# A change to a kernel

A Trainium2 kernel in raw Bass. Each change is traced through the code before it is run; then its result is given, and at the end why.

## The inputs

From the reference program:

~~~python
D_MODEL = 1024
BATCH = 1
SEQ = 256
DEPTH = 2
CHUNK = 64
N_MIXERS = 2
LRU_WIDTH = D_MODEL
LRU_BLOCKS = 8
LRU_BLOCK = LRU_WIDTH // LRU_BLOCKS
CONV_WIDTH = 4
LRU_C = 8.0
FOX_HEADS = 16
FOX_HEAD_DIM = D_MODEL // FOX_HEADS
Q_BLOCK = 2 * CHUNK
D_FF = 7 * D_MODEL // 2
N_EXPERTS = 8
TOP_K = 2
RMS_EPS = 1e-6
N_LRU = (DEPTH + 1) // 2
N_FOX = DEPTH // 2
N_DENSE = (DEPTH + 1) // 2
N_MOE = DEPTH // 2
kernel_name = "hybrid_rglru_fox_moe_trunk"
_drawn_inputs = setup_inputs
def setup_inputs(seed: int = 0) -> dict:
    key = jax.random.key(seed)
    ks = jax.random.split(key, 24)
    f32 = jnp.float32
    nrm = lambda k, shape, s: jax.random.normal(k, shape, f32) * s
    D = D_MODEL
    u = jax.random.uniform(ks[8], (N_LRU, LRU_WIDTH), f32, minval=0.9, maxval=0.999)
    a0 = u ** (1.0 / LRU_C)
    log_lambda = jnp.log(a0) - jnp.log1p(-a0)
    return {
        "x": nrm(ks[0], (BATCH, SEQ, D), 1.0),
        "norm_mix": 1.0 + nrm(ks[1], (DEPTH, D), 0.01),
        "norm_ffn": 1.0 + nrm(ks[2], (DEPTH, D), 0.01),
        "lru_w_in": nrm(ks[3], (N_LRU, D, 2 * LRU_WIDTH), D ** -0.5),
        "lru_conv_w": nrm(ks[4], (N_LRU, CONV_WIDTH, LRU_WIDTH), CONV_WIDTH ** -0.5),
        "lru_conv_b": nrm(ks[5], (N_LRU, LRU_WIDTH), 0.01),
        "lru_w_a": nrm(ks[6], (N_LRU, LRU_BLOCKS, LRU_BLOCK, LRU_BLOCK), LRU_BLOCK ** -0.5),
        "lru_b_a": nrm(ks[7], (N_LRU, LRU_WIDTH), 0.01),
        "lru_w_x": nrm(ks[9], (N_LRU, LRU_BLOCKS, LRU_BLOCK, LRU_BLOCK), LRU_BLOCK ** -0.5),
        "lru_b_x": nrm(ks[10], (N_LRU, LRU_WIDTH), 0.01),
        "lru_log_lambda": log_lambda,
        "lru_w_out": nrm(ks[11], (N_LRU, LRU_WIDTH, D), LRU_WIDTH ** -0.5),
        "fox_w_in": nrm(ks[12], (N_FOX, D, 4 * D + FOX_HEADS), D ** -0.5),
        "fox_b_f": jax.random.uniform(ks[13], (N_FOX, FOX_HEADS), f32, minval=1.0, maxval=6.0),
        "fox_q_gain": 1.0 + nrm(ks[14], (N_FOX, FOX_HEAD_DIM), 0.01),
        "fox_k_gain": 1.0 + nrm(ks[15], (N_FOX, FOX_HEAD_DIM), 0.01),
        "fox_w_out": nrm(ks[16], (N_FOX, D, D), D ** -0.5),
        "ffn_w_gate": nrm(ks[17], (N_DENSE, D, D_FF), D ** -0.5),
        "ffn_w_up": nrm(ks[18], (N_DENSE, D, D_FF), D ** -0.5),
        "ffn_w_down": nrm(ks[19], (N_DENSE, D_FF, D), D_FF ** -0.5),
        "moe_router": nrm(ks[20], (N_MOE, D, N_EXPERTS), D ** -0.5),
        "moe_w_gate": nrm(ks[21], (N_MOE, N_EXPERTS, D, D_FF), D ** -0.5),
        "moe_w_up": nrm(ks[22], (N_MOE, N_EXPERTS, D, D_FF), D ** -0.5),
        "moe_w_down": nrm(ks[23], (N_MOE, N_EXPERTS, D_FF, D), D_FF ** -0.5),
    }
def setup_inputs(seed=0):
    import zlib
    import numpy as np
    out = dict(_drawn_inputs(seed))
    spreads = {}
    factors = {'lru_b_a': 8.0, 'lru_b_x': 4.031, 'fox_q_gain': 4.012, 'fox_k_gain': 4.042}
    for name, (base, spread) in spreads.items():
        noise = np.random.default_rng([zlib.crc32(name.encode()), seed]).standard_normal(out[name].shape)
        drawn = base * np.exp(spread * noise) if base else spread * noise
        out[name] = __import__('jax').numpy.asarray(drawn.astype(out[name].dtype))
    for name, factor in factors.items():
        out[name] = (out[name] * factor).astype(out[name].dtype)
    return out
~~~

## The kernel

This version passes the check below. Parts that the changes do not touch are left out, as marked.

~~~python
from contextlib import ExitStack
import concourse.bass as bass
from concourse import mybir
P = 128
D = 1024
KT = D // P
T = 256
TT = T // P
F = 3584
CW = 512
UK = 4
FC = F // CW
H = 16
HD = D // H
E = 8
CONV = 4
LRU_C = 8.0
EPS = 1e-6
NEG = -1e30
BIG = 3e38
HR = 4
LR = 3
RR = 6
FFN_UNITS = FC * 6
N_IN = 8
N_FFN = N_IN + 4
N_FOX = N_FFN + FFN_UNITS
N_FOXOUT = N_FOX + 16
N_MOE = N_FOXOUT + 4
PAIR_UNITS = 2 * FFN_UNITS
RING, SPLIT, RUN = 10, 3, 2
SKIP = 14
TURNS = (PAIR_UNITS + PAIR_UNITS // SKIP) // RING
assert TURNS * RING == PAIR_UNITS + PAIR_UNITS // SKIP and FFN_UNITS % SPLIT == 0
F32 = mybir.dt.float32
F32R = mybir.dt.float32r
I32 = mybir.dt.int32
ALU = mybir.AluOpType
ACT = mybir.ActivationFunctionType
AX_X = mybir.AxisListType.X
def base(c):
    return 0 if c == 0 else 4 + 6 * (c - 1)
def down(c):
    return base(c + 1) + 4 if c < FC - 1 else FFN_UNITS - 2
PAIRS = 4
PAIR_W = [2 * CW, 2 * CW, 2 * CW, CW]
PAIR_U = [w // CW * 2 for w in PAIR_W]
def turns(steps, jobs=(1, 0)):
    for b in range(0, len(steps), RUN):
        for job in jobs:
            for n in steps[b:b + RUN]:
                yield job, n
def pair_table(opening=False):
    units, place = [], {}
    def stage(kind, p, steps, jobs=(1, 0)):
        width = D if kind == "D" else PAIR_W[p]
        tiles = UK * CW // width
        row, col = (p * 2 * UK, 0) if kind == "D" else (0, p * 2 * CW)
        for job, n in turns(steps, jobs):
            place[kind, job, p, n] = len(units)
            units.append((job, "GUD".index(kind), row + n * tiles, col, width))
    for p in range(PAIRS):
        steps = range(PAIR_U[p])
        if p == 0 and opening:
            for kind, job, few in OPENING_STEPS:
                stage(kind, p, few, (job,))
            continue
        stage("G", p, steps)
        if p:
            stage("D", p - 1, range(0, 2))
        stage("U", p, steps)
        if p:
            stage("D", p - 1, range(2, PAIR_U[p - 1]))
    stage("D", PAIRS - 1, range(PAIR_U[PAIRS - 1]), (0, 1))
    assert len(units) == PAIR_UNITS == len(place)
    return units, place
OPENING_STEPS = (("G", 0, range(4)), ("G", 1, range(2)), ("U", 0, range(4)), ("G", 1, range(2, 4)),
                 ("U", 1, range(4)))
TABLE, PLACE = pair_table()
# ... lines 80 to 85 stand in the diff
def slot(i):
    return PLACES[(i + i // SKIP) % RING]
LANDED = [sum(slot(j) == slot(i) for j in range(i + 1)) for i in range(PAIR_UNITS)]
PER_SLOT = [sum(slot(i) == s for i in range(PAIR_UNITS)) for s in range(RING)]
def last_in_slot(i):
    return max(j for j in range(i - PAIR_UNITS, i) if slot(j % PAIR_UNITS) == slot(i))
class Group:
    def __init__(self, i, ahead=0, opening=False):
        self.i, self.ahead, self.m0 = i, ahead, N_MOE + ahead * PAIR_UNITS
        self.table, self.place, self.heavy = (TABLE_0, PLACE_0, HEAVY_0) if opening else (TABLE, PLACE, HEAVY)
    def units(self, n):
        return at(self.m0 + n, PAIR_UNITS, self.i)
    def nth(self, n, per=1):
        return at(per * self.ahead + n, per, self.i)
    def twice(self, n):
        return at(2 * self.ahead + n, 2, self.i)
    def col(self, later=0):
        return at(2 * (self.ahead + later), 2, self.i)
    def unit(self, kind, job, p, n):
        return self.place[kind, job, p, n % PAIR_U[p]]
    def landed(self, i):
        per = PER_SLOT[slot(i)]
        return at(16 * (LANDED[i] + self.ahead * per), 16 * per, self.i)
    def split(self, n):
        return at(N_MOE + self.ahead * FFN_UNITS + n, FFN_UNITS, self.i)
def freed(group, q):
    return (HEAVY[q - SPLIT] - PAIR_UNITS if q < SPLIT else group.heavy[q - SPLIT]) + 1
def last_dense(place):
    turn, of = (place, RR) if place < RR else (place - RR, LR) if place < RR + LR else (0, HR)
    return max(n for n in range(N_MOE) if n % of == turn)
HEAVY_DONE = PLACE["D", 0, PAIRS - 1, PAIR_U[PAIRS - 1] - 1] + 1
OPENING, SECOND = Group(0, 0, True), Group(0, 1)
AHEAD = [i for i in HEAVY_0 if i < RING]
BOTH = E // 2
LOOPS, LOOPS_MAX = BOTH - 3, E - 3
NC = 2 * E
def hybrid_trunk(nc, x, norm_mix, norm_ffn, lru_w_in, lru_conv_w, lru_conv_b, lru_w_a, lru_b_a, lru_w_x, lru_b_x,
                 lru_log_lambda, lru_w_out, fox_w_in, fox_b_f, fox_q_gain, fox_k_gain, fox_w_out, ffn_w_gate,
                 ffn_w_up, ffn_w_down, moe_router, moe_w_gate, moe_w_up, moe_w_down, out):
    with ExitStack() as ctx:
        def sem(name):
            return ctx.enter_context(nc.semaphore(name))
        def sb(name, shape, dt=F32, where=None):
            return (where or ctx).enter_context(nc.sbuf_tensor(name, shape, dt))
        ps = ctx.enter_context(nc.psum_tensor("ps", [P, 8, CW], F32))
        with ExitStack() as w3:
            ring = sb("ring", [P, RING, UK * CW], where=w3)
        with ExitStack() as w4:
            lows = sb("lows", [P, RING, UK * CW], F32R, where=w4)
        raw = sb("raw", [P, RR, UK * CW])
        wlo = sb("wlo", [P, LR, UK * CW], F32R)
        whi = sb("whi", [P, HR, UK * CW], F32R)
        X = sb("X", [P, TT, D])
        with ExitStack() as r3:
            rows3 = sb("rows3", [P, 3 * D], where=r3)
        with ExitStack() as l3:
            yl_hi, yl_lo = (sb(s, [P, CW], F32R, where=l3) for s in ("yl_hi", "yl_lo"))
            sb("yl_gap", [P, D], where=l3)
            xl = sb("xl", [P, KT, HD], where=l3)
        sb("rows3_home", [P, 3 * D])
        xn = rows3[:, 0:TT * D].rearrange("p (t d) -> p t d", t=TT)
        junk = rows3[:, TT * D:]
        hT_hi = sb("hT_hi", [P, KT, T], F32R)
        hT_lo = sb("hT_lo", [P, KT, T], F32R)
        ident = sb("ident", [P, P])
        ident_r = sb("ident_r", [P, P], F32R)
# ... lines 152 to 154 left out
        mask_r = sb("mask_r", [P, T], F32R)
        head_row = sb("head_row", [P, H], F32R)
# ... lines 157 to 173 left out
        nFT = sb("nFT", [P, T], F32R)
# ... lines 175 to 198 left out
        with ExitStack() as a3:
            oT_hi = sb("oT_hi", [P, KT, T], F32R, where=a3)
            oT_lo = sb("oT_lo", [P, KT, T], F32R, where=a3)
            qT = sb("qT", [P, KT, T], where=a3)
            kT = sb("kT", [P, KT, T], where=a3)
# ... lines 204 to 206 left out
        with ExitStack() as a4:
# ... lines 208 to 220 left out
            aTl = sb("aTl", [P, 2, 2 * UK, HD], where=a4)
# ... lines 222 to 238 left out
        def light_T_bank(p):
            return ps[:, 3, 0:PAIR_W[p] // 2].rearrange("p (a g s) -> p a g s", g=2, s=HD)
# ... lines 241 to 251 left out
        par_T, xn_T, gate_r, gate_i, f_mm, f_cum, f_T, qk_T, scored, probs_T, pv_done, o_T, routed, slotted = (
            sem(s) for s in ("par_T", "xn_T", "gate_r", "gate_i", "f_mm", "f_cum", "f_T", "qk_T", "scored",
# ... lines 254 to 278 left out
        def unit_of(w, rows, col):
            return w[rows * P:(rows + UK) * P, col * CW:(col + 1) * CW].rearrange("(k p) n -> p k n", p=P)
# ... lines 281 to 291 left out
        def front_units():
            for col in (2, 3, 0, 1):
                for rows in (0, UK):
                    yield lru_w_in[0], rows, col
            for rows in (0, UK):
                for col in (0, 1):
                    yield lru_w_out[0], rows, col
            yield from swiglu_units(ffn_w_gate[0], ffn_w_up[0], ffn_w_down[0])
            for col in (0, 1, 2, 3, 4, 6, 5, 7):
                for rows in (0, UK):
                    yield fox_w_in[0], rows, col
            for rows in (0, UK):
                for col in (0, 1):
                    yield fox_w_out[0], rows, col
# ... lines 306 to 314 left out
        def _(sp):
# ... lines 316 to 319 left out
            for n, (w, rows, col) in enumerate(front_units()):
# ... lines 321 to 324 left out
                sp.dma_start(raw[:, n % RR].rearrange("p (k n) -> p k n", k=UK), unit_of(w, rows, col)
# ... lines 326 to 329 left out
            def pair_loads(group):
                experts = [slice(FIRST, FIRST + 1) if group is OPENING else None, None]
                for i in range(PAIR_UNITS):
                    job = group.table[i][0]
                    if group is OPENING and i in AHEAD:
                        continue
# ... lines 336 to 338 left out
                    if group is not OPENING or last_in_slot(i) >= 0:
                        sp.wait_ge(used, group.units(last_in_slot(i) + 1))
# ... lines 341 to 349 left out
            for i in AHEAD:
# ... lines 351 to 355 left out
                load(OPENING, i, slice(FIRST, FIRST + 1))
# ... lines 357 to 373 left out
        def _(pool):
# ... lines 375 to 388 left out
            pool.memset(nFT[:].bitcast(F32), 0.0).then_inc(consts, 1)
# ... lines 390 to 398 left out
            for half in range(2):
                for i, g in enumerate((fox_q_gain, fox_k_gain)):
                    pool.dma_start(qkg[half * HD:(half + 1) * HD, i:i + 1], g.rearrange("a d -> d a")
# ... lines 402 to 404 left out
            for cc in range(4):
# ... lines 406 to 408 left out
                pool.tensor_tensor(ssq[:, 2].rearrange("p (t h) -> p t h", t=TT),
                                   ssq[:, 2].rearrange("p (t h) -> p t h", t=TT),
                                   rstd[:, 4:6].unsqueeze(2).to_broadcast([P, TT, 8]), ALU.mult).then_inc(pow_done, 1)
# ... lines 412 to 415 left out
        def _(act):
            nxt = [1]
            def hi_to(n, group=None):
# ... lines 419 to 427 left out
                while nxt[0] < FFN_UNITS and group.heavy[nxt[0]] <= n:
                    q, i = nxt[0], group.heavy[nxt[0]]
                    act.wait_ge(arrived[slot(i)], group.landed(i))
                    act.wait_ge(used, N_MOE if group is OPENING and q < SPLIT else group.units(freed(group, q)))
# ... lines 432 to 471 left out
            def gates(ch):
                for ready, done, dst, half, bank0 in ((gate_r, sig_r, rg, 0, 4), (gate_i, sig_i, gi, KT, 6)):
                    for i in range(4):
                        c = 4 * ch + i
                        act.wait_ge(ready, 2 * (c // 2) + 2)
                        nc.scalar.activation(dst[:, c], ps[:, bank0 + i // 2, (i % 2) * T:(i % 2 + 1) * T],
# ... lines 478 to 539 left out
            for cc in range(5):
# ... lines 541 to 554 left out
                if 1 <= cc <= 4:
                    q = cc - 1
                    dst = (qT if q < 2 else kT)[:, 4 * (q % 2):4 * (q % 2) + 4]
                    act.wait_ge(qk_T, q + 1)
                    act.wait_ge(qkg_done, 1)
                    nc.scalar.activation(dst.rearrange("p c t -> p (c t)"),
# ... lines 561 to 566 left out
                if cc == 2:
                    act.wait_ge(f_T, 1)
                    nc.scalar.activation(nFT[0:H, :], ps[0:H, 0, 0:T], ACT.Copy).then_inc(fT_hi_done, 1)
# ... lines 570 to 651 left out
            def gathered_hi(group):
                act.wait_ge(m_gat, group.nth(1, 2))
                nc.scalar.activation(xg_hi[:], pair_view()[:, :, 0:P], ACT.Copy)
                nc.scalar.activation(xl[:], pair_view()[:, :, P:P + HD], ACT.Copy).then_inc(m_xh, 1)
# ... lines 656 to 663 left out
            def silu(group, p):
                act.wait_ge(used, group.units(group.unit("G", 0, p, -1) + 1))
# ... lines 666 to 671 left out
            def light_silu(group, p):
                n = PAIR_W[p] // 2
                act.wait_ge(used, group.units(group.unit("G", 1, p, -1) + 1))
# ... lines 675 to 697 left out
            def pair(group, following):
# ... lines 699 to 701 left out
                else:
                    nxt[0] = 1
                    y_to_hi(0, group.units(HEAVY_DONE - PAIR_UNITS), group.nth(0))
                    hi_to(4, group)
                    y_to_hi(1, group.units(0), group.nth(0))
# ... lines 707 to 743 left out
            y_to_hi(0, last.units(HEAVY_DONE), last.nth(1))
            y_to_hi(1, last.units(PAIR_UNITS), last.nth(1))
        @block.tensor
        def _(pe):
            mm = nc.tensor.matmul
            def tokens_unit(m, b, src, k0, tiles, dst, first, last, steps=range(UK), between=None):
                pe.wait_ge(lo_done, at(m, FFN_UNITS, b))
                for k in steps:
                    for t in range(tiles):
                        hi, lo = src(k0 + k, t)
                        mm(dst(t), hi, whi[:, m % HR, k * CW:(k + 1) * CW], start=first and k == 0, stop=False)
                        mm(dst(t), hi, wlo[:, m % LR, k * CW:(k + 1) * CW], start=False, stop=False)
                        ins = mm(dst(t), lo, whi[:, m % HR, k * CW:(k + 1) * CW], start=False, stop=last and k == UK - 1)
# ... lines 757 to 760 left out
            def landed_unit(bank):
                pe.wait_ge(landed[0], 16)
                for c in range(4):
                    dst = ps[:, bank + c // 2, (c % 2) * T:(c % 2 + 1) * T]
                    for k in range(UK):
                        if c == 0:
                            pe.wait_ge(h_f_done, k + 1)
                        ins = mm(dst, raw[:, 0, k * CW + c * P:k * CW + (c + 1) * P], h_f[:, k],
                                 start=k == 0 and c % 2 == 0, stop=False, skip_group_check=True)
                ins.then_inc(used, 1)
            def weights_unit(m, bank, half, columns=range(4)):
                pe.wait_ge(lo_done, m)
                for c in columns:
                    dst = ps[:, bank + c // 2, (c % 2) * T:(c % 2 + 1) * T]
                    for k in range(UK):
                        kk = half * UK + k
                        wh, wl = (w[:, m % n, k * CW + c * P:k * CW + (c + 1) * P] for w, n in ((whi, HR), (wlo, LR)))
                        mm(dst, wh, hT_hi[:, kk], start=half == 0 and k == 0 and c % 2 == 0, stop=False,
                           skip_group_check=True)
                        mm(dst, wh, hT_lo[:, kk], start=False, stop=False, skip_group_check=True)
                        ins = mm(dst, wl, hT_hi[:, kk], start=False, stop=half == 1 and k == UK - 1,
                                 skip_group_check=True)
                if c == 3:
                    ins.then_inc(used, 1)
            def transposes(src, done, banks=(0, 1, 2, 3), k0=0):
                for n, bank in enumerate(banks):
# ... lines 787 to 803 left out
            for t, done in enumerate((xn_done, xn_act)):
# ... lines 805 to 810 left out
            def lru_gates(ch):
                for g, (bank0, done, read) in enumerate(((4, gate_r, sig_r), (6, gate_i, sig_i))):
                    for i in range(4):
# ... lines 814 to 818 left out
                        mm(ps[:, bank0 + i // 2, (i % 2) * T:(i % 2 + 1) * T], wax[:, g, c], xc[:, c],
                           start=i % 2 == 0, stop=True, skip_group_check=True).then_inc(done, 1)
# ... lines 821 to 863 left out
            stream_transposes(1, 1)
            ffn_half(N_FFN + 1, 2, 0)
            pe.wait_ge(h_lo, 16)
            ffn_half(N_FFN + 2, 0, 1)
            ffn_half(N_FFN + 3, 2, 1)
            for c in range(1, FC):
                n = N_FFN + base(c)
                pe.wait_ge(f_silu, 2 * c)
                ffn_half(n, 0, 0)
                if c == 1:
                    ffn_transposes(0)
                ffn_half(n + 1, 0, 1)
                pe.wait_ge(f_alo, c)
                for half in range(2):
                    ffn_half(n + 2 + half, 2, half)
                ffn_down(c - 1, 0)
                ffn_transposes(c)
                ffn_down(c - 1, 1)
            pe.wait_ge(f_alo, FC)
            ffn_down(FC - 1, 0)
            ffn_down(FC - 1, 1, (0, 1))
            stream_transposes(2, 0)
            ffn_down(FC - 1, 1, (2, 3))
            def qk_transposes(q):
                pe.wait_ge(qn_done, q + 1)
                src = xn[:, q % 2].rearrange("p (t n) -> p t n", t=TT)
                for c in range(4):
                    for t in range(TT):
                        ins = nc.tensor.transpose(ps[:, 2 * q + c // 2, (c % 2) * T + t * P:(c % 2) * T + (t + 1) * P],
                                                  src[:, t, c * P:(c + 1) * P], ident[:])
                ins.then_inc(qk_T, 1)
            def right_half(step):
                if step == UK - 1:
                    stream_transposes(2, 1)
            def forget_gates(step):
                for q in range(2 * step, 2 * step + 2):
                    t, k = q // KT, q % KT
                    for n, a in enumerate(of_hT(k, t)):
                        ins = mm(ps[:, 7, t * 2 * H:(t + 1) * 2 * H], a, wf2[:, k], start=q == 0 and n == 0,
                                 stop=k == KT - 1 and n == 1, skip_group_check=True)
                if step == 7:
                    ins.then_inc(f_mm, 1)
            for cc in range(5):
                if cc == 3:
                    pe.wait_ge(f_negF, 1)
                    pe.wait_ge(qk_done, 1)
                    for t in range(TT):
                        ins = nc.tensor.transpose(ps[0:H, 0, t * P:(t + 1) * P], nF[:, t], ident[:])
                    ins.then_inc(f_T, 1)
                if cc == 4:
                    pe.wait_ge(fT_lo_done, 1)
                for half in range(2):
                    if cc == 0:
                        pe.wait_ge(h_lo, 16 + 4 * half + 4)
                    if cc == 1 and half == 0:
                        pe.wait_ge(small_lo, 2)
                    tokens_unit(N_FOX + 2 * cc + half, None, of_hT, UK * half, TT,
                                lambda t: ps[:, 2 * (cc % 4) + t], half == 0, half == 1,
                                between={0: right_half, 1: forget_gates}.get(cc) if half == 0 else None)
                if cc == 2:
                    pe.wait_ge(f_log, 1)
                    mm(ps[:, 7, 64:64 + H], upper[:], fx[:, 7, 0], start=True, stop=True, skip_group_check=True)
                    mm(ps[:, 7, 64 + H:64 + 2 * H], ones[:], fx[:, 7, 0], start=False, stop=False, skip_group_check=True)
                    mm(ps[:, 7, 64 + H:64 + 2 * H], upper[:], fx[:, 7, 1], start=False, stop=True,
                       skip_group_check=True).then_inc(f_cum, 1)
# ... lines 929 to 958 stand in the diff
                    pe.wait_ge(exped, 8 * i + (4, 6, 8)[r % 3])
                    for a in range(4):
                        ins = nc.tensor.transpose(ps[:, 3 * (1 - i % 2) + r % 3, a * P:(a + 1) * P],
                                                  probs[i % 2][:, 4 * (r % 3) + a], ident[:])
                    ins.then_inc(probs_T, 1)
# ... lines 964 to 975 stand in the diff
                                 skip_group_check=True)
                    ins.then_inc(pv_done, 1)
            def fox_unit(n, *steps):
                tokens_unit(N_FOX + 10 + n, None, of_hT, UK * (n % 2), TT, lambda t: ps[:, 6 + t], n % 2 == 0,
                            n % 2 == 1, steps or range(UK))
            def gated(t, k):
                return sg[k // UK][:, t, (k % UK) * P:(k % UK + 1) * P]
            def out_unit(n, *steps):
                pe.wait_ge(o_lo, 2 * (n // 2) + 2)
                tokens_unit(N_FOXOUT + n, None,
                            lambda k, t: (oT_hi[:, k, t * P:(t + 1) * P], oT_lo[:, k, t * P:(t + 1) * P]),
                            UK * (n // 2), TT, lambda t: ps[:, X_BANKS[n % 2] + t], n // 2 == 0, n // 2 == 1,
# ... lines 988 to 1005 stand in the diff
            probs_transposes(2)
            fox_unit(1, 1)
            values(1)
            fox_unit(1, 2)
            values(2)
            probs_transposes(3)
            fox_unit(1, 3)
            probs_transposes(4)
            values(3)
            probs_transposes(5)
            pe.wait_ge(g_sig, 2)
            fox_unit(2, 0)
            values(4)
            fox_unit(2, 1)
            pe.wait_ge(o_done, 8)
# ... lines 1021 to 1038 stand in the diff
            values(6)
            fox_unit(4, 1)
            values(7)
            probs_transposes(9)
            fox_unit(4, 2)
            values(8)
            probs_transposes(10)
            fox_unit(4, 3)
            transposes(gated, o_T, O_BANKS[0:2], 0)
            values(9)
            fox_unit(5, 0)
            probs_transposes(11)
            fox_unit(5, 1)
            values(10)
            fox_unit(5, 2)
            values(11)
            fox_unit(5, 3)
            out_unit(0)
            out_unit(1, 0, 1)
            pe.wait_ge(o_done, 32)
            transposes(gated, o_T, O_BANKS[2:4], UK)
            out_unit(1, 2, 3)
            out_unit(2)
            def keep_busy(count):
                for n in range(count):
                    mm(ps[:, 4 + n % 2], ident_r[:], hT_hi[:, 0:2].rearrange("p k t -> p (k t)"), start=True,
                       stop=True)
            def router(ks):
                for k in ks:
                    pe.wait_ge(h_lo, 24 + k + 1)
                    for t in range(TT):
                        hi, lo = of_hT(k, t)
                        for n, a in enumerate((hi, lo)):
                            ins = mm(ps[:, 7, t * 2 * E:(t + 1) * 2 * E], a, rw2[:, k],
                                     start=t == 0 and k == 0 and n == 0, stop=k == KT - 1 and n == 1,
                                     skip_group_check=True)
                return ins
            out_unit(3, 0, 1)
            stream_transposes(3, 0)
            out_unit(3, 2, 3)
            router(LEFT)
            stream_transposes(3, 1)
            keep_busy(3)
            router(RIGHT).then_inc(routed, 1)
            keep_busy(8)
            pe.wait_ge(picked, 1)
            sel = tk[:, 9]
            mm(ps[:, 7, 64:64 + E], ones[:], sel[:, 0], start=True, stop=False, skip_group_check=True)
            mm(ps[:, 7, 64:64 + E], ones[:], sel[:, 1], start=False, stop=True,
               skip_group_check=True).then_inc(slotted, 1)
            mm(ps[:, 6, 32:32 + E], upper[:], sel[:, 0], start=True, stop=True, skip_group_check=True)
            mm(ps[:, 6, 40:40 + E], ones[:], sel[:, 0], start=False, stop=False, skip_group_check=True)
            mm(ps[:, 6, 40:40 + E], upper[:], sel[:, 1], start=False, stop=True,
               skip_group_check=True).then_inc(slotted, 1)
            keep_busy(10)
            def gather(group, part):
                pe.wait_ge(m_S, group.nth(1))
                h = (hn_hi, hn_lo)[part]
                bank = 0 if group is OPENING and part else 4
                for k in range(KT):
                    for t in range(TT):
                        ins = mm(ps[:, bank + k // 2, k % 2 * T:(k % 2 + 1) * T], h[:, t, k * P:(k + 1) * P], S[:, t],
                                 start=k % 2 == 0 and t == 0, stop=t == 1, skip_group_check=True)
                ins.then_inc(m_gat, 1)
            def scatter_one(bank, job, j, t):
                rows = slice(j * HD, (j + 1) * HD) if job else slice(0, P)
                cols = slice(0, CW) if job else slice(j * CW, (j + 1) * CW)
                for q, y in enumerate((y_hi[job], y_lo[job])):
                    ins = mm(ps[:, bank], ST[rows, job, t * P:(t + 1) * P], y[rows, cols], start=job == 0 and q == 0,
# ... lines 1108 to 1114 left out
            def selection_transposes(group):
                for job in range(2):
                    for t in range(TT):
                        mm(ps[:, 0, job * T + t * P:job * T + (t + 1) * P], S[:, t, job * P:(job + 1) * P],
                           ident_r[:], start=job == 0 and t == 0, stop=True, skip_group_check=True)
                for job in range(2):
                    for t in range(TT):
                        ins = mm(ps[:, 1, 2 * job:2 * job + 2], S[:, t, job * P:(job + 1) * P].bitcast(F32),
                                 cols[:, TT + t], start=job == 0 and t == 0, stop=t == 1, skip_group_check=True)
# ... lines 1124 to 1140 left out
            def heavy_unit(group, i, src, bank, first, last):
# ... lines 1142 to 1145 left out
                for k in range(tiles):
                    hi, lo = src(k)
                    for h in range(width // CW):
                        cols = slice(k * width + h * CW, k * width + (h + 1) * CW)
                        mm(ps[:, bank + h], hi, w_hi[:, cols], start=first and k == 0, stop=False)
                        mm(ps[:, bank + h], hi, w_lo[:, cols], start=False, stop=False)
                        ins = mm(ps[:, bank + h], lo, w_hi[:, cols], start=False, stop=last and k == tiles - 1)
                ins.then_inc(used, 1)
            def light_unit(group, i, src, bank, first, last):
# ... lines 1155 to 1158 left out
                for k in range(tiles):
                    for g in range(2):
                        cols = slice(k * width + g * half, k * width + (g + 1) * half)
                        ins = mm(ps[g * HD:(g + 1) * HD, bank, 0:half], src(k), ring[:, slot(i), cols],
                                 start=first and k == 0, stop=last and k == tiles - 1, skip_group_check=True)
# ... lines 1164 to 1254 left out
            for n in range(6):
                mm(ps[:, 4 + n % 2, 0:T], ident_r[:], mask_r[:], start=True, stop=True)
# ... lines 1257 to 1273 left out
        def _(dve):
# ... lines 1275 to 1382 left out
            def z_to_lo(g):
                cs = slice(4 * g, 4 * g + 4)
# ... lines 1385 to 1400 left out
            for g in range(2):
                cs = slice(4 * g, 4 * g + 4)
# ... lines 1403 to 1416 left out
            nc.vector.tensor_copy(ident_r[:], ident[:]).then_inc(const_r, 1)
            nc.vector.tensor_tensor(head_row[:], ident[:, 0:H], ident[:, 32:32 + H], ALU.add).then_inc(const_r, 1)
            nc.vector.tensor_copy(mask_r[:], mask[:]).then_inc(const_r, 1)
            nc.vector.tensor_copy(iota2[:].rearrange("p (q s) -> p q s", q=2),
                                  iota[:, 0:HD].unsqueeze(1).to_broadcast([P, 2, HD])).then_inc(const_r, 1)
            dve.wait_ge(small_in, 16 * 7)
            nc.vector.tensor_scalar(qkg[:, 0:1], qkg[:, 0:1], float(HD) ** -0.5, None, ALU.mult).then_inc(qkg_done, 1)
# ... lines 1424 to 1458 left out
            dve.wait_ge(used, N_FOX)
            add_to_x(6, 1)
            transposed_lo(2, RIGHT)
            stream_mean_squares(2, 0)
            stream_mean_squares(2, 1)
            dve.wait_ge(pow_done, 3)
            link(nc.vector.tensor_tensor(rms2, rstd[:, 4:6], rstd[:, 4:6], ALU.mult))
            link(nc.vector.tensor_scalar(rms2, rms2, 1.0 / HD, None, ALU.mult))
            for cc in range(5):
                m = N_FOX + 2 * cc + 1
                bank = 2 * (cc % 4)
                lo_to(m + 2)
                if cc < 4:
                    dve.wait_ge(squared, cc + 1)
                    nc.vector.tensor_reduce(ssq[:, 0], junk[:].rearrange("p (h d) -> p h d", d=HD), AX_X, ALU.add
                                            ).then_inc(ssq_done, 1)
                    dve.wait_ge(ssq_done, 2 * cc + 1)
                    for t in range(TT):
                        heads = slice(8 * t, 8 * t + 8)
                        ins = nc.vector.tensor_scalar(ssq[:, 1, heads], ssq[:, 0, heads], rms2[:, t:t + 1], EPS,
                                                      ALU.mult, ALU.add)
                    ins.then_inc(ssq_done, 1)
                if cc == 1:
                    dve.wait_ge(f_mm, 1)
                    for part in range(2):
                        for t in range(TT):
                            c0 = (2 * t + part) * H
                            ins = nc.vector.scalar_tensor_tensor(out=fx[:, 0, t], in0=ps[:, 7, c0:c0 + H],
                                                                 scalar=rstd[:, 4 + t:5 + t],
                                                                 in1=fx[:, 0, t] if part else bf[:], op0=ALU.mult,
                                                                 op1=ALU.add)
                        link(ins)
                    nc.vector.scalar_tensor_tensor(out=fx[:, 1], in0=fx[:, 0], scalar=-1.0, in1=fx[:, 0], op0=ALU.mult,
                                                   op1=ALU.min).then_inc(f_neg, 1)
                    dve.wait_ge(f_exp, 1)
                    half_log = log1p(fx[:, 2], (fx[:, 3], fx[:, 4], fx[:, 5]))
                    link(nc.vector.tensor_scalar(fx[:, 6], fx[:, 0], 0.0, None, ALU.min))
                    nc.vector.scalar_tensor_tensor(out=fx[:, 7], in0=half_log, scalar=-2.0, in1=fx[:, 6], op0=ALU.mult,
                                                   op1=ALU.add).then_inc(f_log, 1)
                elif cc < 4:
                    lo_to(m + 3)
                if cc < 4:
                    dve.wait_ge(pow_done, 3 + 2 * cc + 2)
                    nc.vector.tensor_tensor(xn[:, cc % 2].rearrange("p (h d) -> p h d", d=HD),
                                            ps[:, bank:bank + 2].rearrange("p b (h d) -> p (b h) d", d=HD),
                                            ssq[:, 2].unsqueeze(2).to_broadcast([P, TT * 8, HD]), ALU.mult
                                            ).then_inc(qn_done, 1)
                if cc == 1:
                    lo_to(m + 3)
                    dve.wait_ge(f_cum, 1)
                    nc.vector.tensor_scalar(nF[:].rearrange("p t h -> p (t h)"), ps[:, 7, 64:64 + 2 * H], -1.0, None,
                                            ALU.mult).then_inc(f_negF, 1)
                if cc == 2:
                    dve.wait_ge(fT_hi_done, 1)
                    nc.vector.tensor_tensor(nFT[32:32 + H, :], ps[0:H, 0, 0:T], nFT[0:H, :].bitcast(F32),
                                            ALU.subtract).then_inc(fT_lo_done, 1)
            def row_max_first(i):
                a = 3 * (1 - i % 2)
                dve.wait_ge(scored, 2 * i + 1)
                nc.vector.tensor_reduce(nm[:, i, 0:4], ps[:, a].rearrange("p (j k) -> p j k", k=P), AX_X, ALU.max,
                                        negate=True).then_inc(nmax, 1)
            def row_max_second(i):
                a = 3 * (1 - i % 2)
                dve.wait_ge(scored, 2 * i + 2)
                nc.vector.tensor_reduce(nm[:, i, 4:8],
# ... lines 1524 to 1537 stand in the diff
                                                       scalar=rinv[:, i, r:r + 1], in1=g, op0=ALU.mult,
                                                       op1=ALU.mult).then_inc(o_done, 1)
            def outputs_T_lo(*rounds):
                for r in rounds:
                    dve.wait_ge(o_hi, r + 1)
                    nc.vector.tensor_tensor(oT_lo[:, 2 * r:2 * r + 2].rearrange("p k t -> p (k t)"), ps[:, O_BANKS[r]],
                                            oT_hi[:, 2 * r:2 * r + 2].rearrange("p k t -> p (k t)").bitcast(F32),
                                            ALU.subtract).then_inc(o_lo, 1)
            row_max_first(0)
            row_max_second(0)
            row_max_first(1)
            lo_to(N_FOX + 13)
            row_max_second(1)
            lo_to(N_FOX + 14)
            outputs(0)
            row_max_first(2)
            outputs(1)
            lo_to(N_FOX + 15)
            row_max_second(2)
            row_max_first(3)
            row_max_second(3)
            lo_to(N_FOXOUT)
            outputs_T_lo(0, 1)
            lo_to(N_FOXOUT + 1)
            outputs(2)
            outputs(3)
            lo_to(N_FOXOUT + 3)
            outputs_T_lo(2, 3)
            def gained(j):
                cols = slice(j * CW, (j + 1) * CW)
                if j == 0:
                    dve.wait_ge(gb_in, 16)
                dve.wait_ge(x_done, 5 + j)
                nc.vector.tensor_tensor(xn[:, :, cols], X[:, :, cols], gb[:, cols].unsqueeze(1).to_broadcast([P, TT, CW]),
                                        ALU.mult).then_inc(hn_done, 1)
            for j in range(2):
                dve.wait_ge(used, N_FOXOUT + j + 3)
                add_to_x(X_BANKS[j], j)
                gained(j)
                if j == 0:
                    transposed_lo(3, LEFT)
                    stream_mean_squares(3, 0)
            rank = tk[:, 1]
            for t in range(TT):
                ins = nc.vector.tensor_scalar(rank[:, t], iota[:, 0:E], -1.0, float(E + 1), ALU.mult, ALU.add)
            link(ins)
            nc.vector.tensor_scalar(rank[:, 0, FIRST:FIRST + 1], rank[:, 0, FIRST:FIRST + 1], float(2 * E * T), None,
                                    ALU.add)
            link(nc.vector.tensor_tensor(order[:], iota[:, 0:E].unsqueeze(2).to_broadcast([P, E, E]),
                                         iota[:, 0:E].unsqueeze(1).to_broadcast([P, E, E]), ALU.is_gt))
            transposed_lo(3, RIGHT)
            stream_mean_squares(3, 1)
            def bc(a):
                return a.unsqueeze(2).to_broadcast([P, TT, E])
            dve.wait_ge(routed, 1)
            halves = ps[:, 7, 0:TT * 2 * E].rearrange("p (t h e) -> p t h e", t=TT, h=2)
            logits = tk[:, 0]
            link(nc.vector.tensor_copy(tk[:, 10], halves[:, :, 0]))
            link(nc.vector.tensor_tensor(logits, halves[:, :, 1], tk[:, 10], ALU.add))
            def theirs(a):
                return a.unsqueeze(2).to_broadcast([P, TT, E, E])
            def own(a):
                return a.unsqueeze(3).to_broadcast([P, TT, E, E])
            above, level = prod[:, 0:TT], prod[:, TT:2 * TT]
            nc.vector.tensor_tensor(level, theirs(logits), own(logits), ALU.is_equal)
            link(nc.vector.tensor_tensor(above, theirs(logits), own(logits), ALU.is_gt))
            link(nc.vector.tensor_tensor(level, level, order[:].unsqueeze(1).to_broadcast([P, TT, E, E]), ALU.mult))
# ... lines 1605 to 1612 left out
            def by_rank(rows):
                n = rows.stop - rows.start
                link(nc.vector.tensor_tensor(prod[:, rows], vals[:, rows].unsqueeze(2).to_broadcast([P, n, E, E]),
                                             order[:].unsqueeze(1).to_broadcast([P, n, E, E]), ALU.mult))
                link(nc.vector.tensor_reduce(ranked[:, rows].rearrange("p v r -> p (v r)"),
                                             prod[:, rows].rearrange("p v r e -> p (v r) e"), AX_X, ALU.add))
# ... lines 1619 to 1626 left out
            mark(nc.vector.tensor_tensor(order[:], srt[:, 0].unsqueeze(1).to_broadcast([P, E, E]),
                                         srt[:, 0].unsqueeze(2).to_broadcast([P, E, E]), ALU.is_ge))
# ... lines 1629 to 1632 left out
            link(nc.vector.tensor_tensor(order[:], srt[:, 1].unsqueeze(1).to_broadcast([P, E, E]),
                                         iota[:, 0:E].unsqueeze(2).to_broadcast([P, E, E]), ALU.is_equal))
            by_rank(slice(4, 5))
# ... lines 1636 to 1639 left out
            by_rank(slice(0, 2))
# ... lines 1641 to 1656 left out
            def expert_weights():
# ... lines 1658 to 1664 left out
                by_rank(slice(2, 4))
                nc.vector.tensor_copy(cols[:, TT:2 * TT], ranked[:, 2:4, 0:E:BOTH]).then_inc(m_col, 1)
            def expert_lists():
# ... lines 1668 to 1672 left out
                nc.vector.tensor_scalar(tab[:, 0:2, E + 1:NC:2], ranked[:, 0:2, BOTH:E], -float(HD), None, ALU.add)
                nc.vector.tensor_copy(in_pairs(ids[:, E:NC]), by_size(ranked[:, 4]))
                nc.vector.tensor_scalar(srt[:, 0], vals[:, 5], float(P) + 0.5, None, ALU.is_gt)
                link(nc.vector.tensor_scalar(srt[:, 1], vals[:, 5], float(HD) + 0.5, None, ALU.is_gt))
# ... lines 1677 to 1703 left out
            def product(group, p):
                n, bank = PAIR_W[p], 4
                dve.wait_ge(used, group.units(group.unit("U", 0, p, -1) + 1))
# ... lines 1707 to 1714 left out
            def light_product(group, p):
                n = PAIR_W[p] // 2
                dve.wait_ge(used, group.units(group.unit("U", 1, p, -1) + 1))
                dve.wait_ge(l_silu, group.nth(p + 1, PAIRS))
                nc.vector.tensor_tensor(gl[:, 0:n], gl[:, 0:n], ps[:, 7, 0:n], ALU.mult).then_inc(l_act, 1)
            def light_rows(group):
                bank = 0 if group is OPENING else 4
                dve.wait_ge(m_xl, group.nth(1))
                nc.vector.tensor_tensor(xl[:], ps[:, bank:bank + 4].rearrange("p b n -> p (b n)").rearrange(
                    "p (k c) -> p k c", c=2 * P)[:, :, P:P + HD], xl[:], ALU.add).then_inc(m_xs, 1)
# ... lines 1725 to 1796 left out
def kernel(**inputs):
# ... lines 1798 to 1803 left out
    for name in _INS:
        a = _np.ascontiguousarray(inputs[name])
        arrays[f"in_{name}_dram"] = a
        args.append(nc.dram_tensor(f"in_{name}_dram", a.shape, _mybir.dt.from_np(a.dtype), kind="ExternalInput").ap())
    for i, (shape, dtype) in enumerate(_OUTS):
        dt = _mybir.dt.from_np(_np.dtype(dtype))
        args.append(nc.dram_tensor(f"out_{i}_dram", shape, dt, kind="ExternalOutput").ap())
# ... lines 1811 to 1813 left out
~~~

## The check

Each version is built for the chip and then run in the instruction-level simulator with its race detector on. The run must end, and the outputs must be finite and agree with the reference within bounds. A version can fail by a data race, a semaphore race, a deadlock, NaN or inf, wrong values, a read of memory that it has not written, or a refusal by the build. The simulator fills memory that was never written with NaN and refuses most reads of bytes that still belong to an earlier tile. The race detector takes semaphore waits and drains, with what follows from them, as order. Queue order serves between TensorE's matmuls and transposes, except in the row-tile case below; on another engine it does not order a compute instruction's write after an earlier compute instruction's read, whatever the distance. It also counts as data races, when nothing orders them, two engines on one PSUM bank and 32-partition quadrant, reads included; two matmuls from different row tiles of one tiling mode into one bank and quadrant; and two Pool instructions in which different Q7 cores both read or both write the same 16 partitions, the cores being counted from each operand's start partition. A wait on an engine's compute instruction covers its earlier compute instructions. Most reads of SBUF or PSUM bytes last written under another tensor's name are refused, padding included.

## Change 1, to the kernel above

~~~diff
--- before.py
+++ after.py
@@ -80,6 +80,8 @@
 TABLE_0, PLACE_0 = pair_table(True)
 HEAVY, HEAVY_0 = ([i for i, unit in enumerate(table) if unit[0] == 0] for table in (TABLE, TABLE_0))
 FIRST = 1
+def head(i, r):
+    return 4 * i + 2 * (r % 2) + r // 2
 def at(count, per, i):
     return count if i is None else i * per + count
 PLACES = (2, 3, 4, 5, 9, 7, 0, 1, 8, 6)
@@ -929,30 +931,25 @@
                 if 1 <= cc <= 4:
                     qk_transposes(cc - 1)
             def scores(i, *parts):
-                s, p = i // 2, i % 2
-                rows = slice(p * HD, (p + 1) * HD)
-                for qt in range(TT):
-                    for part in range(1 + qt):
-                        if qt + part not in parts:
-                            continue
-                        bank = 3 * (1 - i % 2) + qt + part
-                        js = range(4) if qt == 0 else range(2 * part, 2 * part + 2)
-                        w = (qt + 1) * P
-                        for n, j in enumerate(js):
-                            h = 8 * s + 2 * j + p
-                            mm(ps[:, bank, n * w:(n + 1) * w], head_row[:, h:h + 1].to_broadcast([P, P]), nFT[:, 0:w],
-                               start=n == 0, stop=False, skip_group_check=True)
-                        mm(ps[:, bank].rearrange("p (j k) -> p j k", k=w)[:, :, w - P:w], ident_r[:],
-                           mask_r[:, P:T].unsqueeze(1).to_broadcast([P, CW // w, P]), start=False, stop=False,
-                           skip_group_check=True)
-                        for n, j in enumerate(js):
-                            c = 4 * s + j
-                            dst = ps[:, bank, n * w:(n + 1) * w]
-                            qs = slice(qt * P, (qt + 1) * P)
-                            ins = mm(dst, qT[rows, c, qs], kT[rows, c, 0:w], start=False, stop=True,
-                                     skip_group_check=True)
-                        if part == qt:
-                            ins.then_inc(scored, 1)
+                units = []
+                for part in parts:
+                    qt = int(part > 0)
+                    bank = 3 * (1 - i % 2) + part
+                    heads = range(4) if qt == 0 else range(2 * part - 2, 2 * part)
+                    w = (qt + 1) * P
+                    for n, r in enumerate(heads):
+                        h = head(i, r)
+                        mm(ps[:, bank, n * w:(n + 1) * w], head_row[:, h:h + 1].to_broadcast([P, P]), nFT[:, 0:w],
+                           start=n == 0, stop=False, skip_group_check=True)
+                        units.append((r % 2, r // 2, qt, ps[:, bank, n * w:(n + 1) * w]))
+                    mm(ps[:, bank].rearrange("p (j k) -> p j k", k=w)[:, :, w - P:w], ident_r[:],
+                       mask_r[:, P:T].unsqueeze(1).to_broadcast([P, CW // w, P]), start=False, stop=False,
+                       skip_group_check=True)
+                for c, p, qt, dst in sorted(units, key=lambda u: u[0:2]):
+                    rows = slice(p * HD, (p + 1) * HD)
+                    ins = mm(dst, qT[rows, 2 * i + c, qt * P:(qt + 1) * P], kT[rows, 2 * i + c, 0:(qt + 1) * P],
+                             start=False, stop=True, skip_group_check=True)
+                ins.then_inc(scored, 1)
             def probs_transposes(*rounds):
                 for r in rounds:
                     i = r // 3
@@ -964,12 +961,12 @@
             def values(*rounds):
                 for r in rounds:
                     i = r // 3
-                    s, p, qt = i // 2, i % 2, int(r % 3 > 0)
+                    qt = int(r % 3 > 0)
                     pe.wait_ge(pT_done, r + 1)
                     for a in range(4):
                         j = a if qt == 0 else 2 * (r % 3 - 1) + a // 2
                         kt = 0 if qt == 0 else a % 2
-                        h = 8 * s + 2 * j + p
+                        h = head(i, j)
                         vs = slice(h * HD, (h + 1) * HD)
                         dst = ps[:, 3 * (1 - i % 2), (4 * qt + j) * HD:(4 * qt + j + 1) * HD]
                         ins = mm(dst, pT[:, r % 2, a], V[:, kt, vs], start=r % 3 == 0 and a == 0, stop=kt == qt,
@@ -988,18 +985,17 @@
                             steps or range(UK))
             pe.wait_ge(qk_done, 3)
             pe.wait_ge(const_r, 3)
-            scores(0, 0, 1)
+            scores(0, 0)
             pe.wait_ge(qk_done, 4)
             fox_unit(0, 0)
-            scores(0, 2)
+            scores(0, 1, 2)
             fox_unit(0, 1)
             pe.wait_ge(v_done, 2)
             scores(1, 0)
             fox_unit(0, 2)
-            scores(1, 1)
             probs_transposes(0)
             fox_unit(0, 3)
-            scores(1, 2)
+            scores(1, 1, 2)
             probs_transposes(1)
             fox_unit(1, 0)
             values(0)
@@ -1021,18 +1017,16 @@
             scores(2, 0)
             values(5)
             fox_unit(2, 2)
-            scores(2, 1)
             fox_unit(2, 3)
-            scores(2, 2)
+            scores(2, 1, 2)
             probs_transposes(6)
             fox_unit(3, 0)
             pe.wait_ge(o_done, 16)
             scores(3, 0)
             probs_transposes(7)
             fox_unit(3, 1)
-            scores(3, 1)
             fox_unit(3, 2, 3)
-            scores(3, 2)
+            scores(3, 1, 2)
             probs_transposes(8)
             pe.wait_ge(v_done, 4)
             fox_unit(4, 0)
@@ -1524,14 +1518,14 @@
                                         ps[:, a + 1:a + 3].rearrange("p b (j k) -> p (b j) k", k=T), AX_X,
                                         ALU.max, negate=True).then_inc(nmax, 1)
             def outputs(i):
-                s, p = i // 2, i % 2
+                s = i // 2
                 dve.wait_ge(exped, 8 * i + 8)
                 link(nc.vector.reciprocal(rinv[:, i], sm[:, i]))
                 dve.wait_ge(pv_done, 3 * i + 3)
                 dve.wait_ge(g_sig, 2 * s + 2)
                 for qt in range(TT):
                     for j in range(4):
-                        h = 8 * s + 2 * j + p
+                        h = head(i, j)
                         g = sg[s][:, qt, (h - 8 * s) * HD:(h - 8 * s + 1) * HD]
                         r = 4 * qt + j
                         nc.vector.scalar_tensor_tensor(out=g, in0=ps[:, 3 * (1 - i % 2), r * HD:(r + 1) * HD],
~~~

### Trace

1. The diff, hunk by hunk.
- Hunk 1 adds `head(i, r) = 4*i + 2*(r % 2) + r // 2`.
- Hunk 2 rewrites `scores`: bias and mask matmuls first for all `parts`, then the q·k matmuls sorted by `(c, p)`. It touches PSUM banks `3*(1 - i%2) + part`, `qT`, `kT`, `head_row`, `nFT`, `mask_r`, and increments `scored` once per call. `rows` now changes inside one call.
- Hunk 3, `values`: `h = head(i, j)` selects the `V` columns.
- Hunk 4: `scores(0,0,1)`, `scores(0,2)` become `scores(0,0)`, `scores(0,1,2)`; `scores(1,1)` merges into `scores(1,1,2)`.
- Hunk 5: the same merge for `i = 2` and `i = 3`.
- Hunk 6, `outputs`: `h = head(i, j)` selects the `sg[s]` columns.

2. Head mapping: do `scores`, `values` and `outputs` agree? For `i = 0`, `r = 0..3` gives `h = 0, 2, 1, 3`; for `i = 3`, `h = 12, 14, 13, 15`. A unit holds `c = r % 2`, `p = r // 2`, and reads chunk `2*i + c`, partitions `p*64..p*64+63`. In the old code chunk `4s + j`, half `p` was head `8s + 2j + p`, that is `2*chunk + p`. New: `2*(2i + c) + p = 4i + 2c + p`, equal to `head(i, r)`. In `values`, slot `j` is `a` for `qt == 0` and `2*(r%3 - 1) + a//2` otherwise, matching `heads = range(2*part - 2, 2*part)`. In `outputs`, `h - 8*s` is 0..3 for even `i` and 4..7 for odd `i`, inside `sg[s]`. The arithmetic is consistent.

3. Count of `scored`. Old: an increment when `part == qt`, two per `i`. New: one per call, two calls per `i`: value `2i+1` after part 0, `2i+2` after parts 1 and 2. `dve.wait_ge(scored, 2 * i + 1)` and `2 * i + 2` keep their meaning, with a final value of 8. The increment rides on the last matmul; the Trainium skill, "PSUM — Partial Sum Buffer", states that matmuls start and complete in program order, so the earlier ones of the call are covered.

4. Accumulation flags. Each bank gets `start=n == 0` on its first bias matmul. In `scores(i,1,2)` the second `start` lands on another bank than the first, so no open group loses its bits. Mask and q·k matmuls add onto columns already written. No value fault arises here.

5. Row tiles in `scores(0, 0)`, the first call. `part = 0`, `qt = 0`, `bank = 3`, `w = 128`. Units `(c, p, columns)`: r=0 `(0,0, 0:128)`, r=1 `(1,0, 128:256)`, r=2 `(0,1, 256:384)`, r=3 `(1,1, 384:512)`. `sorted(units, key=lambda u: u[0:2])` issues:
- `(0,0)`: `qT[0:64, 0, 0:128]`, bank 3, columns 0:128;
- `(0,1)`: `qT[64:128, 0, 0:128]`, bank 3, columns 256:384;
- `(1,0)`: `qT[0:64, 1, ...]`, bank 3, columns 128:256;
- `(1,1)`: `qT[64:128, 1, ...]`, bank 3, columns 384:512.
Each has K = 64 and M = 128, so each writes all four quadrants of bank 3. The Trainium skill, "TensorE: Matmul & The Clock Gate", states that the row tile follows the start partition of `lhsT` and `rhs`: here rows 0 and 64 in alternation, in one tiling mode.

6. Does anything order those four matmuls? The loop body is `rows = slice(...)` and `ins = mm(dst, qT[rows, ...], kT[rows, ...], start=False, stop=True, skip_group_check=True)`. No wait and no drain stands between them; `ins.then_inc(scored, 1)` comes after the loop and is waited on by VectorE. The check accepts queue order between TensorE instructions except across row tiles, and counts two matmuls from different row tiles of one tiling mode into one bank and quadrant as a data race. The Trainium skill, "PSUM — Partial Sum Buffer", agrees: different row tiles cannot write one bank at the same time, software must synchronise them, and disjoint columns of the same bank and quadrant still collide. In the old code `rows` was fixed by `p = i % 2` for the whole call, so each bank saw one row tile per `i`. The new order puts row tile 0 and row tile 64 back to back on bank 3: a bank conflict on every schedule. It repeats in `scores(1,0)` on bank 0, `scores(2,0)` on bank 3 and `scores(3,0)` on bank 0.

7. Row tiles in `scores(i, 1, 2)`, `i = 0`. Part 1: bank 4, r=0 `(0,0)`, r=1 `(1,0)`, both `p = 0`. Part 2: bank 5, r=2 `(0,1)`, r=3 `(1,1)`, both `p = 1`. The sorted order alternates bank 4 rows 0:64 with bank 5 rows 64:128, so each bank has one row tile inside the call. For `i = 1` the banks are 1 and 2 with the same split. Across rounds: bank 4 takes rows 0:64 for `i = 0` and `i = 2`, bank 5 rows 64:128 both times. These calls are free of the conflict; the mapping serves `qt == 1` but not `qt == 0`, where four heads share one bank.

8. Is every chunk of `qT` and `kT` written before its first read? The activation after `act.wait_ge(qk_T, q + 1)` writes `qT[:, 0:4]`, `qT[:, 4:8]`, `kT[:, 0:4]`, `kT[:, 4:8]` for `q = 0..3`. `scores(0,0)` reads chunks 0 and 1 after `pe.wait_ge(qk_done, 3)`; `i = 1` reads chunks 2 and 3; `i = 2, 3` read chunks 4..7, after `pe.wait_ge(qk_done, 4)`. The old `i = 0` read chunks 0..3 under the same wait, a superset. The line that increments `qk_done` is left out.

9. Moved bank writes. Part 1 moves later in every round: bank 4 for `i = 0` now follows `qk_done` 4 and `fox_unit(0, 0)`; for `i = 1`, bank 1 follows `probs_transposes(0)`, which writes bank `3*(1-0) + 0 = 3`, a different bank. For `i = 3`, bank 1 moves behind `fox_unit(3, 1)` and `fox_unit(3, 2, 3)`, which write banks 6 and 7. A write moved later on the TensorE queue keeps every wait it stood behind, and readers wait on `scored` `2i+2` in `row_max_second`. The ScalarE exp waits are left out. No wait was removed with the old block, which held none.

10. Deadlock and build. `probs_transposes(0)` waits `exped >= 4`, fed by round 0, whose two `scores` calls precede it. `probs_transposes(7)` waits `8*2 + 6 = 22`, fed by `scores(2,1,2)`, issued earlier. No cycle appears. Operand shapes and memories match the old ones: output 128 or 256 columns in PSUM, operands in SBUF at partition 0 or 64. The sort key holds two integers, so no access pattern is compared. No allocation grows.

11. Weighing. Values, semaphore counts, flags and space hold. One fault is certain on every schedule: the unsynchronised matmuls from row tiles 0 and 64 into bank 3 in `scores(0, 0)`, met at the second q·k matmul of the first changed call. The forecast is failure by a data race, a PSUM bank conflict between row tiles.

Verdict before the run: it fails with a data race (chance of passing: 6 in 100).

### Result

The version failed with a data race.

~~~text
PsumBankConflict: PSUM bank conflict (core 0): PE WRITE(ps) and the earlier PE WRITE(ps) both use PSUM bank 3, partitions 0-31, and nothing orders them: the earlier instruction is PE instruction #1892 and engine PE is only synchronized with PE instructions through #1830. PSUM collision: two Tensor Engine matmuls from different row tiles (stationary operands at SBUF partitions 0 and 64, tiling mode 64x128) write the same PSUM bank quadrant (partitions 0-127 and 0-127) without ordering. The PE array runs different row tiles of one tiling mode concurrently; on trn2 this is NRT error 1004 (PSUM_COLLISION) at 4 or more fp32 columns per matmul and silently wrong sums at 1-2 columns.
Prior Instruction I-5710 :  PE Matmult out=[dt.float32@ps_set+1536:[[4096, 128], [1, 128]]] in=[dt.float32@kT_set:[[2048, 64], [1, 128]], dt.float32@qT_set:[[2048, 64], [1, 128]]] start_tensor_calc=False stop_tensor_calc=True tile_size=(64, 128) tile_position=(0, 0) 
Current Instruction I-5711 :  PE Matmult out=[dt.float32@ps_set+1792:[[4096, 128], [1, 128]]] in=[dt.float32@kT_set+131072:[[2048, 64], [1, 128]], dt.float32@qT_set+131072:[[2048, 64], [1, 128]]] start_tensor_calc=False stop_tensor_calc=True tile_size=(64, 128) tile_position=(64, 0) 
  Fil
~~~

## Trying a fix

Steps 5 and 6 found this fault: I-5710 at `ps_set+1536`, position (0, 0), and I-5711 at `ps_set+1792`, position (64, 0), share bank 3. The earlier is PE #1892; synchronization reaches #1830. Part 0 needs one completion wait between its two row tiles.

~~~diff
--- before.py
+++ after.py
@@ -131,4 +131,5 @@
             return (where or ctx).enter_context(nc.sbuf_tensor(name, shape, dt))
         ps = ctx.enter_context(nc.psum_tensor("ps", [P, 8, CW], F32))
+        row_tile_done = sem("row_tile_done")
         with ExitStack() as w3:
             ring = sb("ring", [P, RING, UK * CW], where=w3)
@@ -946,5 +947,9 @@
                        mask_r[:, P:T].unsqueeze(1).to_broadcast([P, CW // w, P]), start=False, stop=False,
                        skip_group_check=True)
-                for c, p, qt, dst in sorted(units, key=lambda u: u[0:2]):
+                shared = 0 in parts
+                for n, (c, p, qt, dst) in enumerate(sorted(units, key=lambda u: (u[1], u[0]) if shared else u[0:2])):
+                    if shared and n == 2:
+                        ins.then_inc(row_tile_done, 1)
+                        pe.wait_ge(row_tile_done, i + 1)
                     rows = slice(p * HD, (p + 1) * HD)
                     ins = mm(dst, qT[rows, 2 * i + c, qt * P:(qt + 1) * P], kT[rows, 2 * i + c, 0:(qt + 1) * P],
~~~

Part 0 now issues both `p = 0` products, waits for the second to complete, then issues both `p = 1` products. The four calls reach counts 1 to 4, matching `i + 1`, and the increment precedes its wait, so no cycle arises. `scored` keeps its counts, and parts 1 and 2 keep their alternating order over separate banks. The new risks are one more semaphore and left-out softmax lines that might depend on the old head order; both look small. Chance of passing: 88 in 100.

The patched version passed the check.

The run confirms that the patched version passes, with the new order closing the conflict; it was not run on a chip. The patch cures the fault in every part-0 call, so banks 0 and 3 need no separate repair. It gives up the overlap of the two row tiles in part 0, and its wait holds later TensorE work too. Parts 1 and 2 keep the change's order. The forecast's left-out softmax lines raised no fault in this run.

## Why change 1 failed

The message and the checker give one rule: different row tiles of one tiling mode must not write one bank and quadrant unordered, and TensorE queue order is not enough. The old kernel was protected by `p = i % 2`, which fixed one row tile for the whole call. A chip would be harmed: at 128 fp32 columns per matmul, the message gives error 1004.

The trace in hindsight. Steps 5 and 6 decided it: they named the bank, the two row tiles and the very pair of matmuls reported. Recounted, two details are false, and neither bears on the fault. Step 9 says that bank 1 for `i = 3` moves behind `fox_unit(3, 1)` and `fox_unit(3, 2, 3)`; the old `scores(3, 1)` already followed `fox_unit(3, 1)`, so the write moves behind `fox_unit(3, 2, 3)` only. Step 10 gives outputs of 128 or 256 columns; the mask matmul of part 0 writes all 512 columns of its bank, as it did in the old code. Steps 8 and 9 rested on left-out lines (the `qk_done` increment, the ScalarE exp waits). The patched version keeps the change's call order, its `head` and its sorted order for parts 1 and 2, so the checker accepts the moved writes of step 9 and the bank split of step 7. The repeats in step 6, on banks 0, 3 and 0 for `i = 1, 2, 3`, were never reported by themselves, since the failing run stopped at the first conflict; the patch orders them as well.

To carry over. When a change regroups or sorts matmuls with fewer than 128 contraction rows whose operands start at different partitions, list the (row tile, PSUM bank) pair of each matmul in issue order. Two row tiles of one tiling mode writing one bank and quadrant need an order beyond queue order, such as a completion wait between them, even on disjoint columns; otherwise they must write separate banks or quadrants.
